# A change to a kernel

A Trainium2 kernel in Tile for eight cores. Each change is traced through the code before it is run; then its result is given, and at the end why.

## The reference

~~~python
import jax, jax.numpy as jnp
from jax import lax
import numpy as np
D_MODEL = 1024
BATCH = 1
SEQ = 512
DEPTH = 1
D_MIX = D_MODEL
D_ATTN = D_MIX // 2
N_ATTN_HEADS = 8
HEAD_DIM = D_ATTN // N_ATTN_HEADS
D_CONV = D_MIX - D_ATTN
CONV_WIDTH = 31
Q_BLOCK = 128
D_IN_PROJ = 3 * D_ATTN + N_ATTN_HEADS + 2 * D_CONV
N_KEYS = 128
N_EXPERTS = N_KEYS * N_KEYS
PEER_HEADS = 8
PEER_QUERY_DIM = 256
PEER_HALF = PEER_QUERY_DIM // 2
PEER_TOPK = 16
PEER_CHUNK = 128
D_PLE = 256
EPS = 1e-6
LN_EPS = 1e-5
kernel_name = "hymba_fox_conformer_peer_layer"
def rmsnorm(x, g, eps=EPS):
    xf = x.astype(jnp.float32)
    y = xf * lax.rsqrt(jnp.mean(xf * xf, axis=-1, keepdims=True) + eps)
    return (y * g.astype(jnp.float32)).astype(x.dtype)
def layernorm(x, g, b, eps=LN_EPS):
    xf = x.astype(jnp.float32)
    mu = jnp.mean(xf, axis=-1, keepdims=True)
    var = jnp.mean(jnp.square(xf - mu), axis=-1, keepdims=True)
    y = (xf - mu) * lax.rsqrt(var + eps)
    return (y * g.astype(jnp.float32) + b.astype(jnp.float32)).astype(x.dtype)
def forgetting_attention(q, k, v, logf):
    b, s, h, dh = q.shape
    scale = dh ** -0.5
    qh = q.transpose(0, 2, 1, 3)
    kh = k.transpose(0, 2, 1, 3)
    vh = v.transpose(0, 2, 1, 3)
    F = jnp.cumsum(logf.astype(jnp.float32), axis=1).transpose(0, 2, 1)
    outs = []
    for blk in range(s // Q_BLOCK):
        q0 = blk * Q_BLOCK
        end = q0 + Q_BLOCK
        qb = qh[:, :, q0:end]
        kb = kh[:, :, :end]
        vb = vh[:, :, :end]
        logits = jnp.einsum('bhqd,bhkd->bhqk', qb, kb).astype(jnp.float32) * scale
        logits = logits + F[:, :, q0:end, None] - F[:, :, None, :end]
        qpos = q0 + jnp.arange(Q_BLOCK)
        kpos = jnp.arange(end)
        mask = qpos[:, None] >= kpos[None, :]
        logits = jnp.where(mask[None, None], logits, jnp.finfo(jnp.float32).min)
        probs = jax.nn.softmax(logits, axis=-1)
        outs.append(jnp.einsum('bhqk,bhkd->bhqd', probs.astype(vb.dtype), vb))
    o = jnp.concatenate(outs, axis=2)
    return o.transpose(0, 2, 1, 3).reshape(b, s, h * dh)
def conformer_conv(a, g, conv_w, conv_b, ln_g, ln_b):
    u = a * jax.nn.sigmoid(g)
    y = lax.conv_general_dilated(
        u, conv_w.astype(u.dtype), window_strides=(1,), padding=[(CONV_WIDTH - 1, 0)],
        dimension_numbers=('NWC', 'WIO', 'NWC'), feature_group_count=D_CONV)
    y = y + conv_b.astype(y.dtype)
    y = layernorm(y, ln_g, ln_b)
    return jax.nn.silu(y)
def peer_ffn(xn, w_q, sub_keys1, sub_keys2, expert_u, expert_v):
    b, s, d = xn.shape
    qp = (xn @ w_q).reshape(b, s, PEER_HEADS, PEER_QUERY_DIM)
    q1, q2 = qp[..., :PEER_HALF], qp[..., PEER_HALF:]
    s1 = jnp.einsum('bshd,kd->bshk', q1, sub_keys1).astype(jnp.float32)
    s2 = jnp.einsum('bshd,kd->bshk', q2, sub_keys2).astype(jnp.float32)
    v1, i1 = lax.top_k(s1, PEER_TOPK)
    v2, i2 = lax.top_k(s2, PEER_TOPK)
    cand = (v1[..., :, None] + v2[..., None, :]).reshape(b, s, PEER_HEADS, PEER_TOPK * PEER_TOPK)
    vs, ic = lax.top_k(cand, PEER_TOPK)
    e1 = jnp.take_along_axis(i1, ic // PEER_TOPK, axis=-1)
    e2 = jnp.take_along_axis(i2, ic % PEER_TOPK, axis=-1)
    idx = e1 * N_KEYS + e2
    gates = jax.nn.softmax(vs, axis=-1)
    t = b * s
    n_sel = PEER_HEADS * PEER_TOPK
    xt = xn.reshape(t // PEER_CHUNK, PEER_CHUNK, d)
    it = idx.reshape(t // PEER_CHUNK, PEER_CHUNK, n_sel)
    gt = gates.reshape(t // PEER_CHUNK, PEER_CHUNK, n_sel).astype(xn.dtype)
    def chunk_fn(args):
        xc, ic_, gc = args
        act = jax.nn.gelu(jnp.einsum('ckd,cd->ck', expert_u[ic_], xc))
        return jnp.einsum('ck,ckd->cd', gc * act, expert_v[ic_])
    out = lax.map(chunk_fn, (xt, it, gt))
    return out.reshape(b, s, d)
def setup_float32(seed: int = 0) -> dict:
    key = jax.random.key(0)
    ks = jax.random.split(key, 24)
    f32 = jnp.float32
    nrm = lambda k, shape, sc: jax.random.normal(k, shape, f32) * sc
    gain = lambda k, shape: 1.0 + 0.05 * jax.random.normal(k, shape, f32)
    L = DEPTH
    return {
        "x": nrm(ks[0], (BATCH, SEQ, D_MODEL), 1.0),
        "p": nrm(ks[1], (DEPTH, BATCH, SEQ, D_PLE), 1.0),
        "ln_mix": gain(ks[2], (L, D_MODEL)),
        "w_in": nrm(ks[3], (L, D_MODEL, D_IN_PROJ), D_MODEL ** -0.5),
        "b_fgate": 2.0 + 0.5 * jax.random.normal(ks[4], (L, N_ATTN_HEADS), f32),
        "q_norm": gain(ks[5], (L, HEAD_DIM)),
        "k_norm": gain(ks[6], (L, HEAD_DIM)),
        "conv_w": nrm(ks[7], (L, CONV_WIDTH, 1, D_CONV), CONV_WIDTH ** -0.5),
        "conv_b": nrm(ks[8], (L, D_CONV), 0.02),
        "conv_ln_g": gain(ks[9], (L, D_CONV)),
        "conv_ln_b": nrm(ks[10], (L, D_CONV), 0.02),
        "attn_out_norm": gain(ks[11], (L, D_ATTN)),
        "conv_out_norm": gain(ks[12], (L, D_CONV)),
        "w_out": nrm(ks[13], (L, D_MIX, D_MODEL), D_MIX ** -0.5),
        "ln_ffn": gain(ks[14], (L, D_MODEL)),
        "w_peer_q": nrm(ks[15], (L, D_MODEL, PEER_HEADS * PEER_QUERY_DIM), D_MODEL ** -0.5),
        "sub_keys1": nrm(ks[16], (L, N_KEYS, PEER_HALF), PEER_HALF ** -0.5),
        "sub_keys2": nrm(ks[17], (L, N_KEYS, PEER_HALF), PEER_HALF ** -0.5),
        "expert_u": nrm(ks[18], (L, N_EXPERTS, D_MODEL), D_MODEL ** -0.5),
        "expert_v": nrm(ks[19], (L, N_EXPERTS, D_MODEL), PEER_HEADS ** -0.5),
        "ln_pl": gain(ks[20], (L, D_MODEL)),
        "w_pl_gate": nrm(ks[21], (L, D_MODEL, D_MODEL), D_MODEL ** -0.5),
        "w_pl_proj": nrm(ks[22], (L, D_PLE, D_MODEL), D_PLE ** -0.5),
    }
def reference_float32(x, p, ln_mix, w_in, b_fgate, q_norm, k_norm, conv_w, conv_b, conv_ln_g, conv_ln_b,
              attn_out_norm, conv_out_norm, w_out, ln_ffn, w_peer_q, sub_keys1, sub_keys2,
              expert_u, expert_v, ln_pl, w_pl_gate, w_pl_proj):
    b, s, _ = x.shape
    h = x
    for i in range(DEPTH):
        xn = rmsnorm(h, ln_mix[i])
        z = xn @ w_in[i]
        o = 0
        q = z[..., o:o + D_ATTN]; o += D_ATTN
        k = z[..., o:o + D_ATTN]; o += D_ATTN
        v = z[..., o:o + D_ATTN]; o += D_ATTN
        f_logit = z[..., o:o + N_ATTN_HEADS]; o += N_ATTN_HEADS
        glu_a = z[..., o:o + D_CONV]; o += D_CONV
        glu_g = z[..., o:o + D_CONV]
        q = rmsnorm(q.reshape(b, s, N_ATTN_HEADS, HEAD_DIM), q_norm[i])
        k = rmsnorm(k.reshape(b, s, N_ATTN_HEADS, HEAD_DIM), k_norm[i])
        v = v.reshape(b, s, N_ATTN_HEADS, HEAD_DIM)
        logf = jax.nn.log_sigmoid(f_logit.astype(jnp.float32) + b_fgate[i].astype(jnp.float32))
        y_attn = forgetting_attention(q, k, v, logf)
        y_conv = conformer_conv(glu_a, glu_g, conv_w[i], conv_b[i], conv_ln_g[i], conv_ln_b[i])
        y = jnp.concatenate([rmsnorm(y_attn, attn_out_norm[i]),
                             rmsnorm(y_conv, conv_out_norm[i])], axis=-1)
        h = h + y @ w_out[i]
        h = h + peer_ffn(rmsnorm(h, ln_ffn[i]), w_peer_q[i], sub_keys1[i], sub_keys2[i],
                         expert_u[i], expert_v[i])
        gate = jax.nn.sigmoid(rmsnorm(h, ln_pl[i]) @ w_pl_gate[i])
        h = h + gate * (p[i] @ w_pl_proj[i])
    return h
_drawn_inputs = setup_float32
def setup_float32(seed=0):
    import zlib
    import numpy as np
    out = dict(_drawn_inputs(seed))
    spreads = {}
    factors = {'conv_ln_b': 3.472, 'ln_pl': 8.0}
    for name, (base, spread) in spreads.items():
        noise = np.random.default_rng([zlib.crc32(name.encode()), seed]).standard_normal(out[name].shape)
        drawn = base * np.exp(spread * noise) if base else spread * noise
        out[name] = __import__('jax').numpy.asarray(drawn.astype(out[name].dtype))
    for name, factor in factors.items():
        out[name] = (out[name] * factor).astype(out[name].dtype)
    return out
def setup_inputs():
    return {k: jnp.asarray(v).astype(jnp.bfloat16) for k, v in setup_float32(0).items()}
def reference(**inputs):
    out = reference_float32(**{k: v.astype(jnp.float32) for k, v in inputs.items()})
    return jax.tree.map(lambda v: v.astype(jnp.bfloat16), out)
~~~

## The kernel

This version passes the check below. Parts that the changes do not touch are left out, as marked.

~~~python
import numpy as np
import ml_dtypes
import concourse.bass as bass
import concourse.tile as tile
from concourse import mybir
F32 = mybir.dt.float32
BF = mybir.dt.bfloat16
I32 = mybir.dt.int32
AF = mybir.ActivationFunctionType
OP = mybir.AluOpType
AX = mybir.AxisListType
PSUM = bass.MemoryType.PSUM
GROUPS = [list(range(8))]
ALL = ("core_a", "core_b", "hbm")
def input_shard_spec():
    return {
        "b_fgate": (None, ALL),
        "conv_w": (None, None, None, ALL),
        "conv_b": (None, ALL),
        "expert_u": (None, ALL, None),
        "expert_v": (None, ALL, None),
    }
def bc(ap, axis, n):
    u = ap.unsqueeze(axis)
    shape = list(u.shape)
    shape[axis] = n
# ... lines 27 to 33 stand in the diff
    out = outs[0]
    ET = mybir.EngineType
    order = tc.manual_schedule(engines={ET.PE, ET.DVE, ET.Activation, ET.SP})
    order.__enter__()
    pid = G.partition_id()
    def after(inst, dep):
        tc.add_manual_dep(inst.ins, dep.ins.name,
                          mybir.DependencyInfo(mybir.DependencyClass.Sync, mybir.DependencyReason.DATA), reason="order")
        return inst
    def behind(inst, dep):
        tc.add_manual_dep(inst.ins, dep.ins.name,
                          mybir.DependencyInfo(mybir.DependencyClass.NoSync, mybir.DependencyReason.DATA), reason="order")
        return inst
    sb = tc.alloc_tile_pool(name="sb", bufs=1)
    wk = tc.alloc_tile_pool(name="wk", bufs=2)
    wk1 = tc.alloc_tile_pool(name="wk1", bufs=1)
# ... lines 50 to 52 left out
    def t_(shape, dt, name, a=None, b=None):
        a, b = LIFE.get(name, (0, 5)) if a is None else (a, b)
        size = int(np.prod(shape[1:])) * (4 if dt in (F32, I32) else 2)
        size = -(-size // 64) * 64
        off = 0
        for lo, hi in sorted((lo, hi) for lo, hi, pa_, pb_ in placed if pa_ <= b and a <= pb_):
            if off + size <= lo:
                break
            off = max(off, hi)
        placed.append((off, off + size, a, b))
        return sb.tile(list(shape), dt, name=name, offset=off)
    def PA(shape=(128, 512), dt=F32):
        return pa.tile(list(shape), dt, name="pa_t", tag="pa")
    def PB(shape=(128, 512), dt=F32):
        return pb.tile(list(shape), dt, name="pb_t", tag="pb")
# ... lines 68 to 98 left out
    xTs = [t_((128, 8, 256), BF, "xT%d" % h) for h in range(2)]
    D.dma_start_transpose(xTs[0][:], x[0:256, :])
    cst = t_((128, 192), BF, "cst")
    g24 = t_((24, 128), BF, "g24")
    cwr = t_((16, 128), BF, "cwr")
    V.memset(cwr[:], 0.0)
    S.dma_start(g24[0:8, :], ins["ln_mix"][0].rearrange("(c p) -> c p", p=128))
    S.dma_start(cst[:], ca_d[:, :])
# ... lines 107 to 112 left out
    ident = cst[:, 0:128]
    i2s = cst[:, 128:192]
    win = t_((128, 8, 321), BF, "win")
# ... lines 116 to 127 left out
    bfg = t_((128, 1), BF, "bfg")
    G.dma_start(bfg[:], ins["b_fgate"][0].partition_broadcast(128))
    qkg = t_((128, 2, 64), BF, "qkg")
# ... lines 131 to 134 left out
    tri, ones_f, selm = cft[:, 0:128], cft[:, 128:256], cft[:, 256:384]
    with nc.allow_non_contiguous_dma(reason="conv bias"):
        cbias_b = t_((64, 1), BF, "cbias_b")
        G.dma_start(cbias_b[:], ins["conv_b"].rearrange("a c -> c a"))
    xo = t_((64, 1024), BF, "xo")
    po = t_((64, 256), BF, "po")
# ... lines 141 to 143 left out
    UT = t_((128, 8, 2048), BF, "UT")
    eu = ins["expert_u"][0]
    k12T = t_((128, 2, 128), BF, "k12T")
    iota_i = t_((128, 4, 128), I32, "iota_i")
    G.iota(iota_i[:], [[0, 4], [1, 128]], base=0, channel_multiplier=0)
    iotam = t_((128, 128, 16), BF, "iotam")
    G.iota(iotam[:], [[1, 128], [0, 16]], base=0, channel_multiplier=0, allow_small_or_imprecise_dtypes=True)
    wq = t_((128, 8, 2048), BF, "wq")
    wq_d = ins["w_peer_q"][0].rearrange("(c p) n -> p c n", p=128)
    def warm(n):
        wps = PB((128, 512))
        for _ in range(n):
            T.matmul(wps[:], wsc[:, 0:128], wsc[:], start=True, stop=True)
# ... lines 157 to 161 left out
    eps6 = t_((128, 1), F32, "eps6")
    V.memset(eps6[:], 1e-6)
    eps6x4 = t_((128, 1), F32, "eps6x4")
# ... lines 165 to 167 left out
    one = t_((128, 1), F32, "one")
    V.memset(one[:], 1.0)
    uT = t_((128, 544), BF, "uT")
    V.memset(uT[:], 0.0)
    qkn = t_((128, 4, 2, 72), BF, "qkn")
    V.memset(qkn[:, :, 0, 64:67], 1.0)
    lf = t_((128, 2, 4), F32, "lf")
# ... lines 175 to 177 left out
    gcol = t_((128, 24), F32, "gcol")
    V.tensor_copy(gcol[:], gps0[:])
    gmix, gffn, gpl = gcol[:, 0:8], gcol[:, 8:16], gcol[:, 16:24]
    warm(3)
    cwp = PB((128, 16), BF)
    T.transpose(cwp[:], cwr[:], ident[0:16, 0:16])
    warm(5)
    xg = t_((128, 8, 512), BF, "xg")
    xsq = t_((128, 8, 512), BF, "xsq")
    ssk = t_((128, 4, 2), F32, "ssk")
    sq64 = t_((128, 64), F32, "sq64")
    rs_ps = PB((128, 4))
    def x_half(hf):
        hs = slice(hf * 256, hf * 256 + 256)
        for c in range(8):
            V.tensor_scalar(xg[:, c, hs], xTs[hf][:, c, :], gmix[:, c:c + 1], None, OP.mult)
        k = 5 + hf
        S.activation(xsq[:, 0:k, hs], xTs[hf][:, 0:k, :], AF.Square)
        V.tensor_tensor(xsq[:, k:8, hs], xTs[hf][:, k:8, :], xTs[hf][:, k:8, :], OP.mult)
    def sums(i):
        for c in range(8):
            T.matmul(rs_ps[:, i:i + 1], xsq[:, c, i * 128:(i + 1) * 128], ones_b[:, 0:1], start=(c == 0), stop=(c == 7))
    def z_mm(i):
        zp = PA((128, 321))
        for c in range(8):
            T.matmul(zp[:], xg[:, c, i * 128:(i + 1) * 128], win[:, c, :], start=(c == 0), stop=(c == 7))
        return zp
    ms = t_((128, 4), F32, "ms")
    r = t_((128, 4), F32, "r")
    nr = t_((128, 4), F32, "nr")
    epq = t_((128, 4), F32, "epq")
    fl = t_((128, 4), F32, "fl")
    fa = t_((128, 4), F32, "fa")
    eg = t_((128, 4, 64), F32, "eg")
    ud = t_((128, 4, 64), BF, "ud")
    vn = t_((128, 4, 64), BF, "vn")
    Fn = t_((128, 4), F32, "Fn")
    zps = {}
    def p_rms(h):
        hc = slice(2 * h, 2 * h + 2)
        V.tensor_scalar(ms[:, hc], rs_ps[:, hc], 1.0 / 1024, 1e-6, OP.mult, OP.add)
        V.tensor_scalar(epq[:, hc], ms[:, hc], 64e-6, None, OP.mult)
        S.activation(r[:, hc], ms[:, hc], AF.Ln)
        S.activation(r[:, hc], r[:, hc], AF.Exp, scale=-0.5)
        V.tensor_scalar(nr[:, hc], r[:, hc], -1.0, None, OP.mult)
    def p_sq(i):
        S.activation(sq64[:], zps[i][:, 0:64], AF.Square, accum_out=ssk[:, i, 0:1])
        S.activation(sq64[:], zps[i][:, 64:128], AF.Square, accum_out=ssk[:, i, 1:2])
    def p_eg(i):
        V.tensor_scalar(eg[:, i, :], zps[i][:, 256:320], nr[:, i:i + 1], 40.0, OP.mult, OP.min)
    def p_f(i):
        V.tensor_scalar(fl[:, i:i + 1], zps[i][:, 320:321], r[:, i:i + 1], bff[:, 0:1], OP.mult, OP.add)
    def p_sig(h):
        e = eg[:, 2 * h:2 * h + 2, :]
        S.activation(e, e, AF.Exp)
        S.activation(e, e, AF.Ln, bias=one[:])
        S.activation(e, e, AF.Exp, scale=-1.0)
    def p_fa():
        V.scalar_tensor_tensor(fa[:], fl[:], -1.0, fl[:], OP.mult, OP.min)
        S.activation(fa[:], fa[:], AF.Exp)
        S.activation(fa[:], fa[:], AF.Ln, bias=one[:])
        V.tensor_scalar(fl[:], fl[:], 0.0, None, OP.min)
    def p_ssk():
        V.tensor_tensor(ssk[:], ssk[:], bc(epq[:], 2, 2), OP.add)
        S.activation(ssk[:], ssk[:], AF.Ln, scale=1.0 / 64)
        S.activation(ssk[:], ssk[:], AF.Exp, scale=-0.5)
    def p_lf():
        V.tensor_tensor(lf[:, 0, :], fl[:], fa[:], OP.subtract)
        for i in range(1, 4):
            V.tensor_tensor(lf[:, 1, i:i + 1], lf[:, 1, i - 1:i], lf[:, 0, i - 1:i], OP.add)
    def p_cum():
        F_ps = PB((128, 4))
        T.matmul(F_ps[:], tri, lf[:, 0, :], start=True, stop=False)
        T.matmul(F_ps[:], ones_f, lf[:, 1, :], start=False, stop=True)
        return F_ps
    def p_u(i):
        V.scalar_tensor_tensor(ud[:, i, :], zps[i][:, 192:256], r[:, i:i + 1], eg[:, i, :], OP.mult, OP.mult)
# ... lines 255 to 271 stand in the diff
    kaT = t_((67, 512), BF, "kaT")
    def tr_qk(which, dst, eng):
        tp = PB((128, 512), BF)
        for i in range(4):
            T.transpose(tp[0:67, i * 128:(i + 1) * 128], qkn[:, i, which, 0:67], ident)
        if eng is S:
            S.activation(dst[:], tp[0:67, :], AF.Copy)
        else:
            V.tensor_copy(dst[:], tp[0:67, :])
    def tr_u(h):
        tp = PB((128, 256))
        for i in range(2):
            for a in range(2):
                T.matmul(tp[64 * a:64 * a + 64, i * 128:(i + 1) * 128], ud[:, 2 * h + i, :], ident,
                         start=(i == 0), stop=(i == 1))
        V.tensor_copy(uT[0:64, 30 + 256 * h:286 + 256 * h], tp[0:64, :])
        S.activation(uT[64:128, 29 + 256 * h:285 + 256 * h], tp[64:128, :], AF.Copy)
    ysa = t_((128, 4, 64), BF, "ysa")
    ysc = t_((128, 4, 64), BF, "ysc")
    pes = [t_((128, 512), BF, "pe%d" % i) for i in range(4)]
    pTs = [t_((128, 512), BF, "pT%d" % i) for i in range(4)]
# ... lines 293 to 312 stand in the diff
        sp = PA((128, 512))
        T.matmul(sp[:, 0:W], qaT[:, i * 128:(i + 1) * 128], kaT[:, 0:W], start=True, stop=False)
        T.matmul(sp[:, W - 128:W], ident, neg, start=False, stop=True)
        V.tensor_reduce(nm[:, i:i + 1], sp[:, 0:W], AX.X, OP.max, negate=True)
        S.activation(pes[i][:, 0:W], sp[:, 0:W], AF.Exp, bias=nm[:, i:i + 1], accum_out=sm[:, i:i + 1])
    def a_t(i):
# ... lines 319 to 328 stand in the diff
            T.matmul(op[:], pTs[i][:, kb * 128:(kb + 1) * 128], vn[:, kb, :], start=(kb == 0), stop=(kb == i))
        sps[i] = op
    def a_o(i):
        S.activation(ysa[:, i, :], sps[i][:], AF.Copy, scale=rc[:, i:i + 1])
# ... lines 333 to 339 stand in the diff
    zps[0] = z_mm(0)
    zps[1] = z_mm(1)
    warm(2)
    D.dma_start(cb[:], cb_d[:, :])
    kn = t_((128, 2, 128), BF, "kn")
    D.dma_start(kn[:, 0, :], ins["sub_keys1"][0])
    D.dma_start(kn[:, 1, :], ins["sub_keys2"][0])
    gains = t_((128, 4, 64), BF, "gains")
    for n, nm_ in enumerate(["attn_out_norm", "conv_out_norm", "conv_ln_g", "conv_ln_b"]):
        D.dma_start(gains[:, n, :], bc(ins[nm_][0].rearrange("(r c) -> r c", r=8), 1, 16))
    cit = t_((128, 2 * NC_), I32, "cit")
    D.dma_start(cit[:], ci_d[:, :])
    after(D.dma_start_transpose(UT[:, :, 0:256], eu[0:256, :]), xt1)
    wo = t_((128, 8, 1024), BF, "wo")
    w_out = ins["w_out"][0].rearrange("(k p) n -> p k n", p=128)
    for k in range(8):
# ... lines 356 to 363 stand in the diff
    S.activation(r[:, 0:2], ms[:, 0:2], AF.Ln)
    S.activation(r[:, 0:2], r[:, 0:2], AF.Exp, scale=-0.5)
    x_half(1)
    p_sq(0)
    p_sq(1)
    V.tensor_scalar(nr[:, 0:2], r[:, 0:2], -1.0, None, OP.mult)
    p_eg(0)
    p_eg(1)
    zps[2] = z_mm(2)
    sums(2)
    sums(3)
# ... lines 375 to 383 stand in the diff
    p_eg(2)
    p_eg(3)
    p_sig(1)
# ... lines 387 to 422 stand in the diff
        with tc.collective(replica_groups=GROUPS, shared_outs=[dst], sems=1, stream=stream) as cc:
            (recv,) = cc.sems
# ... lines 425 to 445 stand in the diff
    mo = t_((128, 2, 4), F32, "mo")
# ... lines 447 to 480 stand in the diff
    wsq = t_((128, 4, 64), F32, "wsq")
    wgc = t_((128, 4, 64), F32, "wgc")
    yac = t_((128, 4, 64), F32, "yac")
    yna = t_((128, 4, 64), BF, "yna")
    ync = t_((128, 4, 64), BF, "ync")
    s1 = t_((128, 4), F32, "s1")
# ... lines 487 to 511 stand in the diff
    V.tensor_tensor(ync[:], wgc[:], bc(rcv[:], 2, 64), OP.mult)
# ... lines 513 to 521 stand in the diff
        for i in range(4):
            for par in range(2):
# ... lines 524 to 531 stand in the diff
    def h_nat(k0, k1):
        for k in range(k0, k1):
            for g in range(2):
                for q in range(4):
                    T.matmul(hn_ps[32 * q:32 * q + 32, g, :], yT2[:, k, 2 * g:2 * g + 2, :].rearrange("p i j -> p (i j)"),
# ... lines 537 to 590 stand in the diff
    wp = t_((128, 2, 1024), BF, "wp")
    D.dma_start(wp[:], ins["w_pl_proj"][0].rearrange("(c p) n -> p c n", p=128))
    wg = t_((128, 8, 1024), BF, "wg")
    D.dma_start(wg[:], ins["w_pl_gate"][0].rearrange("(c p) n -> p c n", p=128))
    ha = t_((128, 16, 4, 8, 16), BF, "ha")
    def u_block(e):
        up = PA((128, 8, 64))
        for c in range(8):
            T.matmul(up[:], UT[:, c, e * 128:(e + 1) * 128], xall[:, :, c, :], start=(c == 0), stop=(c == 7))
        S.activation(ha[:, e, :, :, :], up[:].rearrange("p r (i j) -> p i r j", i=4), AF.Gelu_apprx_tanh)
    s_all = []
    for a in range(2):
        s_ps = PB((128, 2, 2, 128))
        for f in range(2):
            for rr in range(2):
                T.matmul(s_ps[:, f, rr, :], qT[:, f, a, 4 * rr:4 * rr + 4, :].rearrange("p h t -> p (h t)"),
                         k12T[:, f, :], start=True, stop=True)
        s_all.append(s_ps)
    def topk_a(a):
        spk = wk1.tile([128, 4, 128], I32, name="spk")
        V.scalar_tensor_tensor(spk[:].rearrange("p f k -> p (f k)"),
                               s_all[a][:].bitcast(I32).rearrange("p f r k -> p (f r k)"), ~127,
                               iota_i[:].rearrange("p r k -> p (r k)"), OP.bitwise_and, OP.bitwise_or)
# ... lines 614 to 625 left out
        for n, (a0, na, nb, off) in enumerate(SEGS):
            V.tensor_tensor(cand[:, :, off:off + na * nb].rearrange("p r (a b) -> p r a b", a=na),
                            bc(v12[:, 0:2, a0:a0 + na], 3, nb), bc(v12[:, 2:4, 0:nb], 2, na), OP.add)
# ... lines 629 to 632 left out
        V.scalar_tensor_tensor(candp[:].rearrange("p r k -> p (r k)"),
                               cand[:].bitcast(I32).rearrange("p r k -> p (r k)"), ~255,
                               cit[:], OP.bitwise_and, OP.bitwise_or)
# ... lines 636 to 649 left out
        V.tensor_tensor(eg2[:], kk[:], bc(kk[:, :, 0], 2, 16), OP.subtract)
# ... lines 651 to 653 left out
    def topk_b(ib, abb, eg2):
        S.activation(eg2[:], eg2[:], AF.Tanh, scale=0.5)
        val = wk.tile([128, 3, 32], BF, name="val")
        oh = wk1.tile([128, 4, 16, 16], BF, name="oh")
        V.tensor_tensor(oh[:], bc(abb[:], 2, 16), bc(iota16, 1, 4), OP.is_equal)
        den = wk.tile([128, 2, 16], F32, name="den")
        V.tensor_scalar(den[:], eg2[:], -1.0, 1.0, OP.mult, OP.add)
        oh2 = wk1.tile([128, 4, 16, 16], BF, name="oh2")
        V.tensor_tensor(oh2[:], oh[:], bc(ib[:], 3, 16), OP.mult)
# ... lines 663 to 700 left out
    precv = t_((128, 4, 1024), BF, "precv")
    def v_part(j, c0, c1):
# ... lines 703 to 705 left out
        def part(e0, e1):
# ... lines 707 to 759 left out
    ppT = t_((128, 2, 64), BF, "ppT")
    tp = PB((128, 2, 64), BF)
# ... lines 762 to 768 left out
    pph = t_((128, 2, 256), F32, "pph")
    ppp = PB((128, 2, 256))
    for c in range(2):
        for g in range(2):
            for q in range(4):
                T.matmul(ppp[32 * q:32 * q + 32, g, :], ppT[:, c, 32 * g:32 * g + 32], wp[:, c, q * 256:(q + 1) * 256],
                         start=(c == 0 and g == 0), stop=(c == 1 and g == 1))
    V.tensor_scalar(pph[:], ppp[:], 0.5, None, OP.mult)
    V.tensor_tensor(hnat[:], hnat[:], pph[:], OP.add)
    ov = out[0].rearrange("(g l r) (q n) -> g q l r n", g=2, r=8, q=4)
    tails = {}
    def tail_tiles(g):
        d = {"g": g}
        d["pTp"] = PB((128, 8, 32))
        d["pnat"] = PB((128, 256))
        d["h2T"] = t_((128, 8, 32), F32, "h2T%d" % g, 4.5, 5)
        d["h2g"] = t_((128, 8, 32), BF, "h2g%d" % g, 4.5, 5)
        d["h2s"] = t_((128, 8, 32), BF, "h2s%d" % g, 4.5, 5)
        d["h2p"] = t_((128, 256), F32, "h2p%d" % g, 4.5, 5)
        return d
    def tail_sum(d, n0, n1):
        g, sl = d["g"], slice(32 * d["g"], 32 * d["g"] + 32)
        for n in range(n0, n1):
            for i in range(2):
                j = 2 * g + i
                T.matmul(d["pTp"][:, n, i * 16:(i + 1) * 16], precv[:, j, n * 128:(n + 1) * 128],
                         selj_t[:, j, j * 16:(j + 1) * 16], start=True, stop=True)
        V.tensor_tensor(d["h2T"][:, n0:n1, :], hT[:, n0:n1, sl], d["pTp"][:, n0:n1, :], OP.add)
        S.activation(d["h2s"][:, n0:n1, :], d["h2T"][:, n0:n1, :], AF.Square)
        V.tensor_tensor(d["h2g"][:, n0:n1, :], d["h2T"][:, n0:n1, :], bc(gpl[:, n0:n1], 2, 32), OP.mult)
        for i in range(2):
            j = 2 * g + i
            for q in range(n0 // 2, n1 // 2):
                T.matmul(d["pnat"][32 * q:32 * q + 32, :], selj_t[:, j, sl], precv[:, j, q * 256:(q + 1) * 256],
                         start=(i == 0), stop=(i == 1))
    def tail_nat(d, n0, n1):
        g, pr = d["g"], slice(16 * n0, 16 * n1)
        V.tensor_tensor(d["h2p"][pr, :], hnat[pr, g, :], d["pnat"][pr, :], OP.add)
    def tail_gate(d, n0, n1):
        if n0 == 0:
            d["gps"] = PB((128, 256))
            d["ss2"] = PB((128, 1))
        for n in range(n0, n1):
            for q in range(4):
                T.matmul(d["ss2"][32 * q:32 * q + 32, :], d["h2s"][:, n, :], ones_b[:, 0:1], start=(n == 0), stop=(n == 7))
        for n in range(n0, n1):
            for q in range(4):
                T.matmul(d["gps"][32 * q:32 * q + 32, :], d["h2g"][:, n, :], wg[:, n, q * 256:(q + 1) * 256],
                         start=(n == 0), stop=(n == 7))
    def tail_out(d, engs, nat):
        g = d["g"]
        r2 = wk.tile([128, 1], F32, name="r2")
        V.tensor_scalar(r2[:], d["ss2"][:], 4.0 / 1024, 4e-6, OP.mult, OP.add)
        G.tensor_tensor(r2[:], r2[:], mhalf[:], OP.pow)
        for n0, n1 in nat:
            tail_nat(d, n0, n1)
        th = t_((128, 256), F32, "th%d" % g, 4.5, 5)
        S.activation(th[:], d["gps"][:], AF.Tanh, scale=r2[:])
        V.tensor_tensor(th[:], th[:], pph[:, g, :], OP.mult)
        osend = t_((128, 256), BF, "osend%d" % g, 4.5, 5)
        V.tensor_tensor(osend[:], th[:], d["h2p"][:], OP.add)
        oall = t_((128, 8, 256), BF, "oall%d" % g)
        exch(oall[:], osend[:], "e4%d" % g, repeat="R p f -> S p R f")
        for q in range(4):
            engs[q % len(engs)].dma_start(ov[g, q], oall[q * 32:(q + 1) * 32, :, :])
    v_tile(2)
    d0, d1 = tail_tiles(0), tail_tiles(1)
    p3 = v_part(3, 0, 512)
    p3(0, 16)
    tail_sum(d0, 0, 8)
# ... lines 839 to 846 stand in the diff
    p3(8, 16)
    tail_gate(d1, 0, 4)
    tail_nat(d1, 0, 4)
    tail_sum(d1, 4, 6)
    tail_nat(d1, 4, 6)
    tail_gate(d1, 4, 6)
    tail_sum(d1, 6, 8)
    tail_gate(d1, 6, 8)
    tail_out(d1, (D, S), ((6, 8),))
    order.__exit__(None, None, None)
    for p in (pb, pa, wk1, wk, sb):
        p.release()
~~~

## The check

Each version is built for the chip and then run in the instruction-level simulator with its race detector on. The run must end, and the outputs must be finite and agree with the reference within bounds. A version can fail by a data race, a semaphore race, a deadlock, NaN or inf, wrong values, a read of memory that it has not written, or a refusal by the build. The simulator fills memory that was never written with NaN and refuses most reads of bytes that still belong to an earlier tile. Tile gives a tile its slot at its first write; tiles of one tag take their slots in the order in which the code first writes them, while other ready work may be reordered; a deadlock over slots is found when the kernel is built.

## Change 1, to the kernel above

~~~diff
--- before.py
+++ after.py
@@ -27,7 +27,7 @@
     return u.to_broadcast(shape)
 SEGS = [(0, 1, 16, 0), (1, 1, 8, 16), (2, 2, 5, 24), (4, 4, 3, 34), (8, 8, 1, 46)]
 NC_ = 54
-LIFE = {'xm': (1, 1), 'w': (1, 1), 'wsq': (1, 1), 'wgc': (1, 1), 'yac': (1, 1), 'yna': (1, 1), 'ync': (1, 1), 's2': (1, 1), 'yT2': (1, 1), 'kn': (0, 1), 'xT0': (0, 0), 'xT1': (0, 0), 'cwr': (0, 0), 'cst': (0, 1), 'g24': (0, 0), 'gcol': (0, 5), 'nr': (0, 0), 'sq64': (0, 0), 'gmix_b': (0, 0), 'gmix': (0, 0), 'qkg': (0, 0), 'bfg': (0, 0), 'cwb': (0, 0), 'cbias_b': (0, 0), 'cbias': (0, 0), 'xT': (0, 0), 'win': (0, 0), 'xsq': (0, 0), 'zf': (0, 0), 'ms': (0, 0), 'r': (0, 0), 'sqk': (0, 0), 'ssk': (0, 0), 'epq': (0, 0), 'qkn': (0, 0), 'qt0': (0, 0), 'qkgain': (0, 0), 'vn': (0, 0), 'fl': (0, 0), 'bff': (0, 0), 'fa': (0, 0), 'lf': (0, 0), 'Fn': (0, 0), 'ag': (0, 0), 'eg': (0, 0), 'ud': (0, 0), 'qaT': (0, 0), 'kaT': (0, 0), 'uT': (0, 0), 'cwf': (0, 0), 'dw': (0, 0), 'cvT': (0, 0), 'ysend': (0, 1), 'gains': (0, 1), 'yrecv': (1, 1), 'sq': (1, 1), 'st': (1, 1), 'mo': (1, 1), 'ra': (1, 1), 'mu2': (1, 1), 'yn': (1, 1), 't0': (1, 1), 'e0': (1, 1), 'ta': (1, 1), 's2': (1, 1), 'rcv': (1, 1), 'hsq': (1, 1), 'rb': (1, 1), 'hg': (1, 1), 'wo': (0, 1), 'xo': (0, 1), 'po': (0, 4), 'wp': (2, 4), 'yT': (1, 1), 'pT2': (0, 0), 'xn': (1, 1.5), 'wq': (0, 1.5), 'UT': (0, 3), 'xall': (1, 3), 'k12T': (0, 5), 'qT': (1.5, 5), 'iotam': (0, 5), 'iota_i': (0, 5), 'cit': (0, 5), 'ha': (2, 5), 'vv': (2, 5), 'wg': (2, 5), 'precv': (3.5, 5), 'oall': (5, 5), 'h2p': (3.5, 5), 'h2T': (3.5, 5), 'h2g': (3.5, 5), 'h2s': (3.5, 5), 'r2': (3.5, 5), 'th': (3.5, 5), 'osend': (3.5, 5), 'hT': (1, 5), 'hnat': (1, 5), 'pph': (1, 5), 'xg': (0, 0), 'gsend0': (2, 4), 'gsend1': (2, 4), 'gall0': (2, 4), 'gall1': (2, 5), 'pe0': (0, 0), 'pe1': (0, 0), 'pe2': (0, 0), 'pe3': (0, 0), 'pT0': (0, 0), 'pT1': (0, 0), 'pT2_': (0, 0), 'pT3': (0, 0), 'nm': (0, 0), 'sm': (0, 0), 'rc': (0, 0), 'sqc': (1, 1), 'sqa': (1, 1), 'rv': (1, 1), 's1': (1, 1), 'ysa': (0, 1), 'ysc': (0, 1), 'yrc': (1, 1), 'yra': (1, 1), 'arrived': (1, 5), 'ppT': (4, 4), 'oall0': (4.5, 5), 'oall1': (4.5, 5)}
+LIFE = {'hgb': (1, 1.5), 'xm': (1, 1), 'w': (1, 1), 'wsq': (1, 1), 'wgc': (1, 1), 'yac': (1, 1), 'yna': (1, 1), 'ync': (1, 1), 's2': (1, 1), 'yT2': (1, 1), 'kn': (0, 1), 'xT0': (0, 0), 'xT1': (0, 0), 'cwr': (0, 0), 'cst': (0, 1), 'g24': (0, 0), 'gcol': (0, 5), 'nr': (0, 0), 'sq64': (0, 0), 'gmix_b': (0, 0), 'gmix': (0, 0), 'qkg': (0, 0), 'bfg': (0, 0), 'cwb': (0, 0), 'cbias_b': (0, 0), 'cbias': (0, 0),  'xT': (0, 0), 'win': (0, 0), 'xsq': (0, 0), 'zf': (0, 0), 'ms': (0, 0), 'r': (0, 0), 'sqk': (0, 0), 'ssk': (0, 0), 'epq': (0, 0), 'qkn': (0, 0), 'qt0': (0, 0), 'qkgain': (0, 0), 'vn': (0, 0), 'fl': (0, 0), 'bff': (0, 0), 'fa': (0, 0), 'lf': (0, 0), 'Fn': (0, 0), 'ag': (0, 0), 'eg': (0, 0), 'ud': (0, 0), 'qaT': (0, 0), 'kaT': (0, 0), 'uT': (0, 0), 'cwf': (0, 0), 'dw': (0, 0), 'cvT': (0, 0), 'ysend': (0, 1), 'gains': (0, 1), 'yrecv': (1, 1), 'sq': (1, 1), 'st': (1, 1), 'mo': (1, 1), 'ra': (1, 1), 'mu2': (1, 1), 'yn': (1, 1), 't0': (1, 1), 'e0': (1, 1), 'ta': (1, 1), 's2': (1, 1), 'rcv': (1, 1), 'hsq': (1, 1), 'rb': (1, 1), 'hg': (1, 1), 'wo': (0, 1), 'xo': (0, 1), 'po': (0, 4), 'wp': (2, 4), 'yT': (1, 1), 'pT2': (0, 0), 'xn': (1, 1.5), 'wq': (0, 1.5), 'UT': (0, 3), 'xall': (1, 3), 'k12T': (0, 5), 'qT': (1.5, 5), 'iotam': (0, 5), 'iota_i': (0, 5), 'cit': (0, 5), 'ha': (2, 5), 'vv': (2, 5), 'wg': (2, 5), 'precv': (3.5, 5), 'oall': (5, 5), 'h2p': (3.5, 5), 'h2T': (3.5, 5), 'h2g': (3.5, 5), 'h2s': (3.5, 5), 'r2': (3.5, 5), 'th': (3.5, 5), 'osend': (3.5, 5), 'hT': (1, 5), 'hnat': (1, 5), 'pph': (1, 5), 'xg': (0, 0), 'gsend0': (2, 4), 'gsend1': (2, 4), 'gall0': (2, 4), 'gall1': (2, 5), 'pe0': (0, 0), 'pe1': (0, 0), 'pe2': (0, 0), 'pe3': (0, 0), 'pT0': (0, 0), 'pT1': (0, 0), 'pT2_': (0, 0), 'pT3': (0, 0), 'nm': (0, 0), 'sm': (0, 0), 'rc': (0, 0), 'sqc': (1, 1), 'sqa': (1, 1), 'rv': (1, 1), 's1': (1, 1), 'ysa': (0, 1), 'ysc': (0, 1), 'yrc': (1, 1), 'yra': (1, 1), 'arrived': (1, 5), 'ppT': (4, 4), 'oall0': (4.5, 5), 'oall1': (4.5, 5)}
 def kernel(tc: tile.TileContext, ins: dict, outs: list) -> None:
     nc = tc.nc
     V, S, G, T, D = nc.vector, nc.scalar, nc.gpsimd, nc.tensor, nc.sync
@@ -255,17 +255,18 @@
     def p_q(i):
         V.scalar_tensor_tensor(qkn[:, i, 0, 0:64], zps[i][:, 0:64], ssk[:, i, 0:1], qkgain[:], OP.mult, OP.mult)
     def p_k(i):
-        if i < 2:
-            S.activation(qkn[:, i, 1, 0:64], zps[i][:, 64:128], AF.Copy, scale=ssk[:, i, 1:2])
-        else:
-            V.tensor_scalar(qkn[:, i, 1, 0:64], zps[i][:, 64:128], ssk[:, i, 1:2], None, OP.mult)
+        S.activation(qkn[:, i, 1, 0:64], zps[i][:, 64:128], AF.Copy, scale=ssk[:, i, 1:2])
     def p_v(i):
         S.activation(vn[:, i, :], zps[i][:, 128:192], AF.Copy, scale=r[:, i:i + 1])
     def p_F(F_ps):
         V.tensor_scalar(Fn[:], F_ps[:], -1.0, None, OP.mult)
+        p_q(0)
         V.tensor_copy(qkn[:, :, 1, 64], Fn[:])
+        p_q(1)
         V.tensor_tensor(Fn[:], Fn[:], qkn[:, :, 1, 64], OP.subtract)
+        p_q(2)
         V.tensor_copy(qkn[:, :, 1, 65], Fn[:])
+        p_q(3)
         V.tensor_tensor(Fn[:], Fn[:], qkn[:, :, 1, 65], OP.subtract)
         V.tensor_copy(qkn[:, :, 1, 66], Fn[:])
     qaT = t_((67, 512), BF, "qaT")
@@ -293,20 +294,21 @@
     nm = t_((128, 4), F32, "nm")
     sm = t_((128, 4), F32, "sm")
     rc = t_((128, 4), F32, "rc")
-    cvT = t_((64, 512), BF, "cvT")
+    cvT = t_((128, 512), BF, "cvT")
     dw = t_((128, 16, 64), BF, "dw")
     sps = {}
-    def conv(h, m0, m1):
-        if m0 == 0:
-            sps["c", h] = PB((64, 256))
-        for m in range(m0, m1):
-            T.matmul(sps["c", h][:], dw[:, m, :], uT[:, 2 * m + 256 * h:2 * m + 256 * h + 256], start=(m == 0), stop=(m == 15))
+    def conv(h):
+        sps["c", h] = PB((128, 256))
+        for m in range(0, 16, 2):
+            for a in range(2):
+                T.matmul(sps["c", h][64 * a:64 * a + 64, :], dw[:, m + a, :],
+                         uT[:, 2 * (m + a) + 256 * h:2 * (m + a) + 256 * h + 256], start=(m == 0), stop=(m == 14))
     def conv_out(h):
         S.activation(cvT[:, 256 * h:256 * h + 256], sps["c", h][:], AF.Identity, bias=cbias[:])
     def conv_tr():
-        tc_ = PB((128, 4, 64), BF)
+        tc_ = PB((128, 4, 64))
         for i in range(4):
-            T.transpose(tc_[:, i, :], cvT[:, i * 128:(i + 1) * 128], ident[0:64, 0:64])
+            T.matmul(tc_[:, i, :], cvT[:, i * 128:(i + 1) * 128], i2s, start=True, stop=True)
         V.tensor_copy(ysc[:], tc_[:])
     def a_s(i):
         W = (i + 1) * 128
@@ -319,10 +321,7 @@
         tp = PB((128, 512), BF)
         for kb in range(i + 1):
             T.transpose(tp[:, kb * 128:(kb + 1) * 128], pes[i][:, kb * 128:(kb + 1) * 128], ident)
-        if i == 3:
-            S.activation(pTs[i][:], tp[:], AF.Copy)
-        else:
-            V.tensor_copy(pTs[i][:, 0:(i + 1) * 128], tp[:, 0:(i + 1) * 128])
+        V.tensor_copy(pTs[i][:, 0:(i + 1) * 128], tp[:, 0:(i + 1) * 128])
     def a_v(i):
         op = PB((128, 64))
         for kb in range(i + 1):
@@ -333,7 +332,8 @@
     x_half(0)
     bff = t_((128, 1), F32, "bff")
     qkgain = t_((128, 64), F32, "qkgain")
-    cbias = t_((64, 1), F32, "cbias")
+    cbias = t_((128, 1), F32, "cbias")
+    V.memset(cbias[:], 0.0)
     V.tensor_tensor(dw[:], bc(i2s, 1, 16), bc(cwp[:], 2, 64), OP.mult)
     sums(0)
     sums(1)
@@ -356,8 +356,8 @@
         for b in range(2):
             D.dma_start(wo[:, k, b * 512:(b + 1) * 512], w_out[:, k, b * 512:(b + 1) * 512])
     wq_loads = []
-    for i in range(8):
-        for b in range(4):
+    for b in range(4):
+        for i in range(8):
             wq_loads.append(D.dma_start(wq[:, i, b * 512:(b + 1) * 512], wq_d[:, i, b * 512:(b + 1) * 512]))
     V.tensor_scalar(ms[:, 0:2], rs_ps[:, 0:2], 1.0 / 1024, 1e-6, OP.mult, OP.add)
     V.tensor_scalar(epq[:, 0:2], ms[:, 0:2], 64e-6, None, OP.mult)
@@ -375,9 +375,9 @@
     zps[3] = z_mm(3)
     warm(3)
     V.tensor_scalar(ms[:, 2:4], rs_ps[:, 2:4], 1.0 / 1024, 1e-6, OP.mult, OP.add)
+    p_sig(0)
     S.activation(r[:, 2:4], ms[:, 2:4], AF.Ln)
     S.activation(r[:, 2:4], r[:, 2:4], AF.Exp, scale=-0.5)
-    p_sig(0)
     V.tensor_copy(bff[:], bfg[:])
     V.tensor_scalar(epq[:, 2:4], ms[:, 2:4], 64e-6, None, OP.mult)
     V.tensor_scalar(nr[:, 2:4], r[:, 2:4], -1.0, None, OP.mult)
@@ -387,36 +387,29 @@
     p_u(0)
     p_u(1)
     tr_u(0)
-    warm(2)
+    warm(1)
+    for i in range(4):
+        p_f(i)
     p_u(2)
     p_u(3)
-    for i in range(4):
-        p_f(i)
     p_fa()
-    conv(0, 0, 4)
+    conv(0)
     tr_u(1)
-    conv(0, 4, 16)
+    p_lf()
+    conv_out(0)
+    conv(1)
     p_sq(2)
     p_sq(3)
-    p_lf()
     V.tensor_tensor(qkgain[:], qkg[:, 0, :], qkg[:, 1, :], OP.mult)
     F_ps = p_cum()
-    conv(1, 0, 16)
+    conv_out(1)
+    V.tensor_scalar(qkgain[:], qkgain[:], 0.125, None, OP.mult)
     p_ssk()
-    V.tensor_scalar(qkgain[:], qkgain[:], 0.125, None, OP.mult)
-    V.tensor_copy(cbias[:], cbias_b[:])
-    p_k(0)
-    p_k(1)
-    conv_out(0)
+    conv_tr()
+    warm(2)
+    for i in range(4):
+        p_k(i)
     p_F(F_ps)
-    p_k(2)
-    p_k(3)
-    for i in range(4):
-        p_q(i)
-    conv_out(1)
-    tr_qk(1, kaT, S)
-    conv_tr()
-    tr_qk(0, qaT, V)
     for i in range(4):
         p_v(i)
     def exch(dst, src, stream, **kw):
@@ -425,21 +418,11 @@
             inc = cc.remote_dma_broadcast_einops(dst, src, remote_sem=recv, **kw)
             cc.wait_inc(recv, inc, acquire=[dst])
     yrc = t_((128, 4, 64), BF, "yrc")
+    yra = t_((128, 4, 64), BF, "yra")
     exch(yrc[:].rearrange("p i c -> p (i c)"), ysc[:].rearrange("p i c -> p (i c)"), "e1c", rearrange="R (j S) c -> S (R j) c")
-    yra = t_((128, 4, 64), BF, "yra")
-    a_s(0)
-    a_s(1)
-    a_s(2)
-    a_t(0)
-    a_t(1)
-    hp = PA((128, 8, 64))
-    for n in range(8):
-        T.matmul(hp[:, n, :], xo[:, n * 128:(n + 1) * 128], ident[0:64, 0:64], start=(n == 0), stop=False)
-    hn_ps = PA((128, 2, 256))
-    for g in range(2):
-        for q in range(4):
-            T.matmul(hn_ps[32 * q:32 * q + 32, g, :], ident[0:64, 32 * g:32 * g + 32], xo[:, q * 256:(q + 1) * 256],
-                     start=(g == 0), stop=False)
+    tr_qk(0, qaT, S)
+    tr_qk(1, kaT, V)
+    warm(2)
     sqc = t_((128, 4, 64), F32, "sqc")
     sqa = t_((128, 4, 64), F32, "sqa")
     st = t_((128, 2, 4), F32, "st")
@@ -447,34 +430,6 @@
     rv = t_((128, 4), F32, "rv")
     mu2 = t_((128, 4), F32, "mu2")
     xm = t_((128, 4, 64), F32, "xm")
-    first = S.activation(sqc[:], yrc[:], AF.Square)
-    a_s(3)
-    V.tensor_reduce(st[:, 1, :], yrc[:], AX.X, OP.add)
-    V.tensor_reduce(st[:, 0, :], sqc[:], AX.X, OP.add)
-    V.reciprocal(rc[:], sm[:])
-    a_v(0)
-    a_t(2)
-    stp = PB((128, 2, 4))
-    T.matmul(stp[:].rearrange("p a i -> p (a i)"), selm, st[:].rearrange("p a i -> p (a i)"), start=True, stop=True)
-    a_o(0)
-    a_v(1)
-    a_t(3)
-    a_o(1)
-    V.tensor_scalar(mo[:], stp[:], 1.0 / 512, None, OP.mult)
-    a_v(2)
-    V.tensor_tensor(mu2[:], mo[:, 1, :], mo[:, 1, :], OP.mult)
-    a_v(3)
-    V.tensor_tensor(mu2[:], mo[:, 0, :], mu2[:], OP.subtract)
-    V.tensor_scalar(rv[:], mu2[:], 0.0, 1e-5, OP.max, OP.add)
-    S.activation(rv[:], rv[:], AF.Ln)
-    S.activation(rv[:], rv[:], AF.Exp, scale=-0.5)
-    a_o(2)
-    S.preload_act_table_set("gelu_apprx_tanh_and_others")
-    for i in range(4):
-        V.scalar_tensor_tensor(xm[:, i, :], yrc[:, i, :], mo[:, 1, i:i + 1], gains[:, 2, :], OP.subtract, OP.mult)
-    V.tensor_scalar(ysa[:, 3, :], sps[3][:], rc[:, 3:4], None, OP.mult)
-    exch(yra[:].rearrange("p i c -> p (i c)"), ysa[:].rearrange("p i c -> p (i c)"), "e1a", rearrange="R (j S) c -> S (R j) c")
-    warm(4)
     t0 = t_((128, 4, 64), F32, "t0")
     e0 = t_((128, 4, 64), F32, "e0")
     w = t_((128, 4, 64), F32, "w")
@@ -487,25 +442,69 @@
     s2 = t_((128, 4), F32, "s2")
     ra = t_((128, 4), F32, "ra")
     rcv = t_((128, 4), F32, "rcv")
+    a_s(3)
+    a_s(2)
+    V.tensor_reduce(st[:, 1, :], yrc[:], AX.X, OP.add)
+    S.activation(sqc[:], yrc[:], AF.Square)
+    a_s(1)
+    a_s(0)
+    V.tensor_reduce(st[:, 0, :], sqc[:], AX.X, OP.add)
+    stp = PB((128, 2, 4))
+    a_t(3)
+    T.matmul(stp[:].rearrange("p a i -> p (a i)"), selm, st[:].rearrange("p a i -> p (a i)"), start=True, stop=True)
+    V.tensor_scalar(mo[:], stp[:], 1.0 / 512, None, OP.mult)
+    V.reciprocal(rc[:], sm[:])
+    V.tensor_tensor(mu2[:], mo[:, 1, :], mo[:, 1, :], OP.mult)
+    a_v(3)
+    a_t(2)
+    V.tensor_tensor(mu2[:], mo[:, 0, :], mu2[:], OP.subtract)
+    a_v(2)
+    a_t(1)
+    V.tensor_scalar(rv[:], mu2[:], 0.0, 1e-5, OP.max, OP.add)
+    a_o(3)
+    a_v(1)
+    a_t(0)
+    a_o(2)
+    S.activation(rv[:], rv[:], AF.Ln)
+    S.activation(rv[:], rv[:], AF.Exp, scale=-0.5)
+    a_v(0)
+    a_o(1)
+    for i in range(4):
+        V.scalar_tensor_tensor(xm[:, i, :], yrc[:, i, :], mo[:, 1, i:i + 1], gains[:, 2, :], OP.subtract, OP.mult)
+    a_o(0)
+    exch(yra[:].rearrange("p i c -> p (i c)"), ysa[:].rearrange("p i c -> p (i c)"), "e1a", rearrange="R (j S) c -> S (R j) c")
+    for i in range(4):
+        V.scalar_tensor_tensor(t0[:, i, :], xm[:, i, :], rv[:, i:i + 1], gains[:, 3, :], OP.mult, OP.add)
+    hp = PA((128, 8, 64))
+    for n in range(8):
+        T.matmul(hp[:, n, :], xo[:, n * 128:(n + 1) * 128], ident[0:64, 0:64], start=(n == 0), stop=False)
+    hn_ps = PA((128, 2, 256))
+    for g in range(2):
+        for q in range(4):
+            T.matmul(hn_ps[32 * q:32 * q + 32, g, :], ident[0:64, 32 * g:32 * g + 32], xo[:, q * 256:(q + 1) * 256],
+                     start=(g == 0), stop=False)
+    tkk = PB((128, 2, 128), BF)
+    for f in range(2):
+        T.transpose(tkk[:, f, :], kn[:, f, :], ident)
+    warm(4)
+    V.tensor_scalar(e0[:], t0[:], -1.0, 40.0, OP.mult, OP.min)
+    S.activation(e0[:], e0[:], AF.Exp)
+    S.activation(e0[:], e0[:], AF.Ln, bias=one[:])
+    S.activation(e0[:], e0[:], AF.Exp, scale=-1.0)
+    V.tensor_copy(k12T[:], tkk[:])
     for h in range(2):
         hh = slice(2 * h, 2 * h + 2)
-        for i in range(2 * h, 2 * h + 2):
-            V.scalar_tensor_tensor(t0[:, i, :], xm[:, i, :], rv[:, i:i + 1], gains[:, 3, :], OP.mult, OP.add)
-        S.activation(e0[:, hh, :], t0[:, hh, :], AF.Tanh, scale=0.5)
-    for h in range(2):
-        hh = slice(2 * h, 2 * h + 2)
-        V.scalar_tensor_tensor(w[:, hh, :], e0[:, hh, :], 1.0, t0[:, hh, :], OP.add, OP.mult)
-        for i in range(2 * h, 2 * h + 2):
-            V.scalar_tensor_tensor(wsq[:, i, :], w[:, i, :], 1.0, w[:, i, :], OP.mult, OP.mult, accum_out=s2[:, i:i + 1])
-    S.preload_act_table_set("natural_log_exp_and_others")
+        V.tensor_tensor(w[:, hh, :], t0[:, hh, :], e0[:, hh, :], OP.mult)
+    for i in range(4):
+        V.scalar_tensor_tensor(wsq[:, i, :], w[:, i, :], 1.0, w[:, i, :], OP.mult, OP.mult, accum_out=s2[:, i:i + 1])
     sp2 = PB((128, 4))
     T.matmul(sp2[:], selm, s2[:], start=True, stop=True)
     V.tensor_tensor(wgc[:], w[:], bc(gains[:, 1, :], 1, 4), OP.mult)
     for i in range(4):
-        second = V.scalar_tensor_tensor(sqa[:, i, :], yra[:, i, :], 1.0, yra[:, i, :], OP.mult, OP.mult, accum_out=s1[:, i:i + 1])
-    S.activation(rcv[:], sp2[:], AF.Ln, bias=eps6x4[:], scale=1.0 / 512)
+        V.scalar_tensor_tensor(sqa[:, i, :], yra[:, i, :], 1.0, yra[:, i, :], OP.mult, OP.mult, accum_out=s1[:, i:i + 1])
+    S.activation(rcv[:], sp2[:], AF.Ln, bias=eps6[:], scale=1.0 / 512)
     S.activation(rcv[:], rcv[:], AF.Exp, scale=-0.5)
-    warm(1)
+    warm(2)
     sp1 = PB((128, 4))
     T.matmul(sp1[:], selm, s1[:], start=True, stop=True)
     warm(1)
@@ -513,9 +512,6 @@
     V.tensor_tensor(yac[:], yra[:], bc(gains[:, 0, :], 1, 4), OP.mult)
     S.activation(ra[:], sp1[:], AF.Ln, bias=eps6[:], scale=1.0 / 512)
     S.activation(ra[:], ra[:], AF.Exp, scale=-0.5)
-    for i, d in enumerate(wq_loads):
-        if 2 <= i:
-            after(d, first if i < 18 else second)
     yT2 = t_((128, 8, 4, 16), BF, "yT2")
     def folded(part, src):
         fp = PB((128, 4, 64))
@@ -524,8 +520,8 @@
                 T.matmul(fp[64 * par:64 * par + 64, i, :], src[:, i, :], foldm[:, par, :], start=(i == 0), stop=(i == 3))
         V.tensor_copy(yT2[:, 4 * part:4 * part + 4, :, :].rearrange("p r i j -> p i r j"),
                       fp[:].rearrange("p i (r j) -> p i r j", r=4))
-    def h_t(part):
-        for n in range(8):
+    def h_t(part, n0, n1):
+        for n in range(n0, n1):
             for k in range(4 * part, 4 * part + 4):
                 T.matmul(hp[:, n, :], wo[:, k, n * 128:(n + 1) * 128], yT2[:, k, :, :].rearrange("p i j -> p (i j)"),
                          start=False, stop=(part == 0 and k == 3 and n == 7))
@@ -537,54 +533,51 @@
                              wo[:, k, q * 256:(q + 1) * 256], start=False, stop=(k == 3 and g == 1))
     folded(1, ync)
     V.tensor_tensor(yna[:], yac[:], bc(ra[:], 2, 64), OP.mult)
-    h_t(1)
+    h_t(1, 0, 4)
     folded(0, yna)
-    h_t(0)
+    h_t(1, 4, 8)
+    h_t(0, 0, 8)
     hT = t_((128, 8, 64), F32, "hT")
     hsq = t_((128, 8, 64), BF, "hsq")
     hg = t_((128, 8, 64), F32, "hg")
+    hgb = t_((128, 8, 64), BF, "hgb")
     S.activation(hsq[:], hp[:], AF.Square)
+    V.tensor_tensor(hgb[:], hp[:], bc(gffn[:], 2, 64), OP.mult)
     V.tensor_tensor(hg[:], hp[:], bc(gffn[:], 2, 64), OP.mult)
-    h_nat(4, 7)
+    h_nat(4, 6)
     ssp = PB((128, 64))
     for n in range(8):
         T.matmul(ssp[:], ones_b[:], hsq[:, n, :], start=(n == 0), stop=(n == 7))
-    h_nat(7, 8)
-    h_nat(0, 4)
     rb = t_((128, 64), F32, "rb")
     S.activation(rb[:], ssp[:], AF.Ln, bias=eps6[:], scale=1.0 / 1024)
     S.activation(rb[:], rb[:], AF.Exp, scale=-0.5)
     S.preload_act_table_set("gelu_apprx_tanh_and_others")
     xn = t_((128, 8, 64), BF, "xn")
     V.tensor_tensor(xn[:], hg[:], bc(rb[:], 1, 8), OP.mult)
-    V.tensor_copy(hT[:], hp[:])
     xall = t_((128, 8, 8, 64), BF, "xall")
     exch(xall[:].rearrange("p r c t -> p r (c t)"), xn[:].rearrange("p c t -> p (c t)"), "e2",
          repeat="R p f -> S p R f")
     hnat = t_((128, 2, 256), F32, "hnat")
-    V.tensor_copy(hnat[:], hn_ps[:])
     arrived = t_((1, 256), BF, "arrived")
     D.dma_start(arrived[:], xall[0:1, 0, 0:4, :])
     for e0_, e1_ in ((256, 512), (512, 1024), (1024, 1536), (1536, 2048)):
         D.dma_start_transpose(UT[:, :, e0_:e1_], eu[e0_:e1_, :])
-    tkk = PB((128, 2, 128), BF)
-    for f in range(2):
-        T.transpose(tkk[:, f, :], kn[:, f, :], ident)
-    V.tensor_copy(k12T[:], tkk[:])
     qT = t_((128, 2, 2, 8, 32), BF, "qT")
     for hh in range(2):
         qp = PB((128, 8, 64))
         for m in range(8):
             col = (hh * 8 + m) * 128
             for c in range(8):
-                T.matmul(qp[:, m, :], wq[:, c, col:col + 128], xn[:, c, :], start=(c == 0), stop=(c == 7))
+                T.matmul(qp[:, m, :], wq[:, c, col:col + 128], hgb[:, c, :], start=(c == 0), stop=(c == 7))
         for f in range(2):
-            dstv = qT[:, f, :, hh * 4:(hh + 1) * 4, :].rearrange("p a h t -> p h a t")
-            srcv = qp[:].rearrange("p (h f) (a t) -> p f h a t", f=2, a=2)[:, f]
-            if f == 0:
-                S.activation(dstv, srcv, AF.Copy)
-            else:
-                V.tensor_copy(dstv, srcv)
+            V.tensor_tensor(qT[:, f, :, hh * 4:(hh + 1) * 4, :].rearrange("p a h t -> p h a t"),
+                            qp[:].rearrange("p (h f) (a t) -> p f h a t", f=2, a=2)[:, f],
+                            bc(rb[:].rearrange("p (a t) -> p a t", a=2), 1, 4), OP.mult)
+        if hh == 0:
+            V.tensor_copy(hT[:], hp[:])
+            h_nat(6, 8)
+    h_nat(0, 4)
+    V.tensor_copy(hnat[:], hn_ps[:])
     vv = t_((128, 16, 1024), BF, "vv")
     ev = ins["expert_v"][0].rearrange("(e p) n -> p e n", p=128)
     vv_loads = [D.dma_start(vv[:, i * 2:(i + 1) * 2, :], ev[:, i * 2:(i + 1) * 2, :]) for i in range(8)]
@@ -839,8 +832,8 @@
     p3 = v_part(3, 512, 768)
     p3(0, 8)
     tail_gate(d0, 0, 8)
+    tail_out(d0, (D,), ((0, 8),))
     p3(8, 16)
-    tail_out(d0, (D,), ((0, 8),))
     p3 = v_part(3, 768, 1024)
     p3(0, 8)
     tail_sum(d1, 0, 4)
~~~

### Trace

**Step 1. The hunks, in order.**
- LIFE gains `'hgb': (1, 1.5)`.
- `p_k` runs on S only. `p_F` interleaves `p_q(0..3)`.
- `cvT` grows to 128 partitions. `conv(h)` fills two 64-partition halves of one PB tile. `conv_tr` uses matmuls against `i2s` into an fp32 PB tile.
- `a_t` always copies on V.
- `cbias` becomes (128,1) with a memset.
- `wq` loads are reordered. `p_sig(0)` moves earlier.
- The middle block is reordered: `p_f`, `conv`, `conv_out`, `conv_tr`, `p_k`, `p_F`. `V.tensor_copy(cbias[:], cbias_b[:])` leaves.
- The attention block runs 3 down to 0. `hp`, `hn_ps` and `tkk` move.
- silu goes from Tanh to Exp/Ln/Exp, with `eps6` in place of `eps6x4`.
- `first`, `second` and the `after` edges on the `wq` loads go.
- `h_t` is split. `hgb` feeds the query matmul and `rb` scales its result. `hT`, `h_nat` and `hnat` move later.
- `tail_out(d0)` comes before `p3(8, 16)`.

**Step 2. `p_k`, `p_F`.** Are the inputs of `p_q` ready inside `p_F`? `p_ssk()` and both `qkgain` operations precede the call. `p_q(i)` writes `qkn[:, i, 0, 0:64]`; the F columns are `qkn[:, :, 1, 64..66]`, so the bytes are disjoint. Column 64 is written before the subtract that reads it back. Closed.

**Step 3. `conv` by hand.** m takes 0, 2, ..., 14.
- First trip, m=0: a=0 writes partitions 0-63 with `dw[:, 0, :]`, and a=1 writes 64-127 with `dw[:, 1, :]`, both with start.
- Middle trip, m=6: taps 6 and 7, neither flag set.
- Last trip, m=14: taps 14 and 15, both with stop.

Does the second start erase the first half? The Trainium skill's PSUM page states that the bits clear per bank and per 32-partition quadrant written. Quadrants 0-1 and 2-3 are separate, so both sums survive.

`conv(0)` now runs wholly before `tr_u(1)`. For index 15 it reads columns 30..285. In rows 64-127, `tr_u(0)` wrote 29..284, so column 285 still holds the zero from `V.memset(uT[:], 0.0)`. Those rows are shifted by one, so index 15 there is tap 31 of a 31-tap filter, whose weight comes from the zero-filled `cwr`. The product is finite and zero. Closed.

**Step 4. `conv_tr`.** `cvT[:, i*128:(i+1)*128]` is 128x128 and `i2s` is 128x64. The `dw` line multiplies `i2s` with taps on both partition halves, so it acts as two stacked identities, and the product adds the two halves. The tile is 4·64·4 = 1024 bytes, one bank. Each column group is a single matmul, so a later start clears bits and not data. The shape agrees with `ysc`.

**Step 5. Who writes `cbias`?** The read is `S.activation(cvT[...], sps["c", h][:], AF.Identity, bias=cbias[:])`. The new writer is `V.memset(cbias[:], 0.0)`. The earlier writer, `V.tensor_copy(cbias[:], cbias_b[:])`, stands among the removed lines of the 387 hunk.

Is there a replacement such as a copy into partitions 0-63? From the creation of `cbias` to `conv_out(1)`, the code is printed throughout: 333-339 diff, 340-355 printed, 356-363 diff, 364-374 printed, 375-383 diff, 384-386 printed, 387 onward diff. No line there writes `cbias` again. `cbias_b` is still loaded by `G.dma_start` and no printed line reads it. Left-out lines before 333 cannot write `cbias`, which does not exist yet. So the bias is zero on all 128 partitions, and `conv_b` does not reach the output.

**Step 6. Size of the loss.** `conv_b` has spread 0.02. With a of unit spread, u = a·sigmoid(g) has spread near 0.54, and the convolution keeps it because `conv_w` has spread 31^-0.5. After layernorm the missing term is about 0.02/0.54 ≈ 0.037 per channel. Layernorm subtracts only the mean over channels, so most of it stays.

Through silu, rmsnorm and `w_out` this is a few percent of the convolution half of the mix, roughly 0.03 in h. It also moves the expert scores, and through `ln_pl` (times 8) the gate logits by a tenth or so. That is above bf16 rounding. The bounds are not printed, so failure is probable rather than certain.

**Step 7. PB and PA order.** Pool sizes are left out. Four `zps` live at once imply at least four PA slots. `a_s(3..0)` take them after `p_v(3)`. `hp` and `hn_ps` follow the score tiles, which are read by V and S earlier in their orders.

PB runs a_t3, stp, a_v3, a_t2, a_v2, a_t1, a_v1, a_t0, a_v0. If the four slots pass on in turn, a_v2 waits for the `pTs[3]` copy, a_t1 for `mo`, and a_v1 for `a_o(3)`, which needs `rc`, issued after `mo`; a_v0 then waits for `a_o(2)`, which precedes the `rv` Ln on S. No cycle appears.

**Step 8. silu and eps.** `e0` = exp(-ln(1+exp(min(-t0,40)))) is the sigmoid, so w = t0·e0 is silu itself, where the old form held twice that. `eps6` therefore replaces `eps6x4` correctly.

**Step 9. Query path.** `qT` = (wqᵀ·hgb)·rb equals wqᵀ·xn up to rounding. `bc(rb (p a t), 1, 4)` gives p,4,a,t, matching `p h a t`. Each instruction has one PSUM input. `hgb` is written on V before the matmuls.

**Step 10. Late `h_nat`.** `wo` has life (0, 1) and `yT2` (1, 1), yet `h_nat(6, 8)` and `h_nat(0, 4)` now follow the first write of `qT`, life (1.5, 5). Could `qT` lie over them? `qT` takes 2048 bytes at the lowest gap, probably old `yrc`/`yra`/`sqc` ground, but early placements are left out, so this stays open. If it overlapped, V would have to wait for PE work that does not itself wait for `qT`.

**Step 11. Remainder.** The accumulation into `hn_ps` still ends at k=3, g=1. `h_t` ends at part 0, k=3, n=7. `first` and `second` have no remaining printed use. `tail_out(d0)` uses `gps` and `ss2`, filled by `tail_gate(d0, 0, 8)` just before it.

**Step 12. Weighing.** The dropped `conv_b` occurs on every schedule: the memory is written, nothing races, and the numbers stay finite. The overlap question of step 10 is only possible. The forecast is wrong values; the main doubt is whether a bias of spread 0.02 exceeds the bounds.

Verdict before the run: it gives wrong values (chance of passing: 22 in 100).

### Result

The version gave wrong values.

~~~text
AssertionError: relative error 3.128830e-02 > 2e-2
assert 0.03128830255358303 < 0.02
~~~

## Trying a fix

Step 5 found it: the change drops `V.tensor_copy(cbias[:], cbias_b[:])`, so `cbias` keeps its memset zeros and `conv_b` never reaches the output. The measured relative error, 3.128830e-02 against the bound 2e-2, fits the few percent of step 6. The bias must enter one half only.

~~~diff
--- before.py
+++ after.py
@@ -380,4 +380,5 @@
     S.activation(r[:, 2:4], r[:, 2:4], AF.Exp, scale=-0.5)
     V.tensor_copy(bff[:], bfg[:])
+    V.tensor_copy(cbias[0:64, :], cbias_b[:])
     V.tensor_scalar(epq[:, 2:4], ms[:, 2:4], 64e-6, None, OP.mult)
     V.tensor_scalar(nr[:, 2:4], r[:, 2:4], -1.0, None, OP.mult)
~~~

The copy follows the memset on V and precedes both `conv_out` calls. Partitions 0-63 carry `conv_b` and 64-127 stay zero, so the sum over `i2s` in `conv_tr` adds the bias exactly once. No space or slot is added, and the DMA into `cbias_b` waits on nothing later. What remains is a second numerical fault under the first, such as rounding in the new query path; that does not look likely. Chance of passing: 90 in 100.

The patched version passed the check.

The run confirms that the missing copy was the fault; the patched version was not run on a chip. The patch cures the fault: `conv_b` reaches both `conv_out` calls and enters each sum once. It gives up no part of the change and adds only one small V instruction. Directly before `conv_out(0)` would do as well by the code. The pass also ends the try's doubt about the query path, for this check.

## Why change 1 failed

The deciding rule comes from the code: each byte of an operand holds what its last writer put there. A memset makes the bytes written, so neither NaN nor a refused read marks the lost copy, and only the comparison of values can. Before the change, `cbias` had 64 partitions and `V.tensor_copy(cbias[:], cbias_b[:])` stood before `conv_out(0)`, which protected the read. A chip would lose the bias in the same way; this was not run there.

The trace in hindsight. The forecast was right. Step 5 decided it by listing the lines between the creation of `cbias` and `conv_out(1)`, and step 6's estimate had the right size.

Step 3 has false words: "taps 6 and 7" and "taps 14 and 15". Those are `dw` entries, each holding two taps: entries 6 and 7 hold taps 12 to 15, and entries 14 and 15 hold taps 28 to 31, as the step's own remark on tap 31 implies.

Step 7's four PB slots are an assumption, since the pools are left out. Step 10's placement of `qT` is a guess; the patched version built and passed the check with that order unchanged, which settles the doubt for this build. Steps 9 and 10 did not test `rb`, life (1, 1), which is still read after `qT` is first written; the pass covers that too.

To carry over. When a change widens a small operand and adds a memset for it, check that some line still copies the real data into it, after the memset and before the first read. The memset turns a lost write into finite zeros that only a value comparison can catch.
